# A change to a kernel

A Trainium2 kernel in raw Bass. Each change is traced through the code before it is run; then its result is given, and at the end why.

## The inputs

From the reference program:

~~~python
D_MODEL = 1024
BATCH = 1
SEQ = 512
DEPTH = 1
GRID_W = 64
CTX_LEN = 256
EPS = 1e-6
N_MOD = 6
SSD_EXPAND = 2
D_SSD = SSD_EXPAND * D_MODEL
SSD_HEADDIM = 64
SSD_HEADS = D_SSD // SSD_HEADDIM
SSD_GROUPS = 4
SSD_HPG = SSD_HEADS // SSD_GROUPS
SSD_STATE = 128
SSD_CONV = 3
SSD_CHUNK = 128
D_BC = SSD_GROUPS * SSD_STATE
D_XBC = D_SSD + 2 * D_BC
DT_MIN = 1e-3
DT_MAX = 1e-1
ATT_HEADS = 16
ATT_KV_HEADS = 4
ATT_GROUP = ATT_HEADS // ATT_KV_HEADS
ATT_HEADDIM = 64
WINDOW = 128
ATT_BLOCK = 128
D_Q = ATT_HEADS * ATT_HEADDIM
D_KV = ATT_KV_HEADS * ATT_HEADDIM
ROPE_BASE = 10000.0
D_FF = 2816
FFN_CONV = 3
N_BRANCH = 2
Z0 = 0
XBC0 = Z0 + D_SSD
DT0 = XBC0 + D_XBC
Q0 = DT0 + 2 * SSD_HEADS
K0 = Q0 + D_Q
V0 = K0 + D_KV
G0 = V0 + D_KV
D_IN = G0 + N_BRANCH * D_MODEL
DEPTH_2 = 4
N_MIXERS = 3
N_SGU_LAYERS = (DEPTH_2 + 2) // 3
N_RWKV_LAYERS = (DEPTH_2 + 1) // 3
N_MLA_LAYERS = DEPTH_2 // 3
RMS_EPS = 1e-6
SGU_WIDTH = 2 * D_MODEL
SGU_CHUNK = 128
SGU_GROUPS = 8
MLA_ROPE = 64
def setup_inputs(seed=0):
    out = dict(first_inputs(seed))
    for name, value in second_inputs(seed + 1).items():
        if name != "x":
            out[name + "_2"] = value
    return out
def setup_inputs(seed=0):
    import zlib
    import numpy as np
    out = dict(_drawn_inputs(seed))
    spreads = {}
    factors = {'ctx': 3.501,
     'b_mod': 4.769,
     'norm1_g': 3.985,
     'norm2_g': 3.273,
     'ssd_conv_b': 8.0,
     'ssd_d': 26.944,
     'ssd_norm_g': 6.044,
     'att_sink': 8.0,
     'ffn_conv_b': 8.0,
     'ctx_2': 4.617,
     'c_ctx_2': 2.815,
     'sgu_gain_2': 8.0,
     'sgu_b_s_2': 8.0,
     'rwkv_w_lora1_2': 4.47,
     'rwkv_w_lora2_2': 4.64,
     'rwkv_a0_2': 8.0,
     'rwkv_k_k_2': 8.0,
     'rwkv_k_a_2': 8.0,
     'rwkv_ln_gain_2': 8.0,
     'rwkv_ln_bias_2': 8.0,
     'mla_q_norm_2': 8.0,
     'mla_kv_norm_2': 8.0,
     'mla_w_uq_2': 3.778,
     'mla_qk_gain_q_2': 8.0,
     'mla_qk_gain_k_2': 8.0}
    for name, (base, spread) in spreads.items():
        noise = np.random.default_rng([zlib.crc32(name.encode()), seed]).standard_normal(out[name].shape)
        drawn = base * np.exp(spread * noise) if base else spread * noise
        out[name] = __import__('jax').numpy.asarray(drawn.astype(out[name].dtype))
    for name, factor in factors.items():
        out[name] = (out[name] * factor).astype(out[name].dtype)
    return out
~~~

## The kernel

This version passes the check below. Parts that the changes do not touch are left out, as marked.

~~~python
from contextlib import ExitStack
import concourse.bass as bass
import numpy as np
from concourse import mybir
from concourse.alu_op_type import AluOpType as ALU
F32 = mybir.dt.float32
ACT = mybir.ActivationFunctionType
AX = mybir.AxisListType
P = 128
D = 1024
KD = D // P
TL, TC = 512, 256
# ... lines 13 to 32 left out
CH = 64
BLK = 32
NBLK = 2 * T // CH
NC = T // CH
LORA = 64
MH, NOPE, ROPE, VD = 16, 128, 64, 128
# ... lines 39 to 59 left out
WSLOT = 5120
# ... lines 61 to 69 left out
A_HC = A_HL + KD * TL
A_W = A_HC + KD * TC
# ... lines 72 to 87 left out
        half, lo = f % 32, f % 32 < 16
# ... lines 89 to 116 left out
def prepare(inp):
    g = {n: np.asarray(v) for n, v in inp.items()}
    rows = lambda v: np.broadcast_to(v.reshape(1, -1), (P, v.size))
    half = lambda v: np.concatenate([v, v]).reshape(P, 1)
# ... lines 121 to 175 left out
def prepare2(g, a, ktile):
# ... lines 177 to 187 left out
    both = lambda w: tiles(np.concatenate([w[0], w[1]], 1))
# ... lines 189 to 200 left out
    both = lambda w: np.concatenate([w[0::2], w[1::2]], 3).reshape(MH // 2, P, -1)
    heads = np.zeros((MH, P, Mla.WORDS), np.float32)
# ... lines 203 to 209 left out
class Chip:
# ... lines 211 to 213 left out
        self.psum = ctx.enter_context(nc.psum_tensor("psum", [P, 8, 512], F32))
# ... lines 215 to 225 left out
    def sem(self, name):
        turn = self.n_stages % 2
        num = FIRST_SEM + turn * STAGE_SEMS + self.n_sems[turn]
        self.n_sems[turn] += 1
        assert self.n_sems[turn] <= STAGE_SEMS, name
        with self.nc.semaphore(name, num=num) as handle:
            return handle
# ... lines 233 to 235 left out
    def view(self, at, *shape):
        n = int(np.prod(shape))
        v = self.sbuf[:, at:at + n]
        if len(shape) == 2:
            v = v.rearrange("p (a b) -> p a b", b=shape[1])
        if len(shape) == 3:
            v = v.rearrange("p (a b c) -> p a b c", b=shape[1], c=shape[2])
        return v
    def bank(self, b, n=512, at=0):
        return self.psum[:, b, at:at + n]
# ... lines 246 to 265 left out
        self.chip, self.dram, self.n, self.words = chip, chip.dram[name], n, words
# ... lines 267 to 270 left out
    def view(self, u, *shape):
        return self.chip.view(A_W + self.slot(u) * WSLOT, *shape)
# ... lines 273 to 288 left out
    last = None
    for n, (w, x) in enumerate(pairs):
        last = nc.tensor.matmul(out, w, x, start=(n == 0), stop=(n == len(pairs) - 1))
# ... lines 292 to 300 left out
        self.chip, self.nc = chip, chip.nc
# ... lines 302 to 318 left out
        for at, name in ((A_VEC, "vec"), (A_CONST, "const"), (A_XL, "x_in"), (A_XC, "ctx1_in")):
# ... lines 320 to 356 left out
        self.rows = chip.view(A_WORK, n, 512)[0:2]
        self.cond_ready, self.copied, self.turned = (chip.sem(weights + s) for s in ("_cond", "_copied", "_turned"))
# ... lines 359 to 388 left out
class SideModulation:
# ... lines 390 to 395 left out
        self.chip, self.nc = chip, chip.nc
        self.slot = [chip.view(SIDE + b * D, D) for b in range(self.SLOTS)]
        self.rows = chip.view(SIDE + self.SLOTS * D, 3, D)
        self.banks = chip.psum[:, 6:8].rearrange("p b w -> p (b w)")
        self.sums = chip.view(A_SIDE, self.SLOTS, 2)
# ... lines 401 to 414 left out
    def plan(self, host, i, u):
# ... lines 416 to 424 left out
        before = len(steps[0]) if u == 1 else 0
        earlier = before if kinds[0] == kind else 0
# ... lines 427 to 451 left out
class Norm(Stage):
# ... lines 453 to 458 left out
        at = self.work
# ... lines 460 to 464 left out
    def scalar(self, act):
# ... lines 466 to 472 left out
        done = 0
# ... lines 474 to 479 left out
    def tensor(self, pe):
        done = 0
# ... lines 482 to 573 left out
class Dt(Stage):
# ... lines 575 to 580 left out
        self.decay = chip.view(SSDW + 4 * NT * 64, 64)
# ... lines 582 to 591 left out
    def scalar(self, act):
        biased, expd, decay = self.steps
# ... lines 594 to 598 left out
    def vector(self, dve):
        v = self.nc.vector
        biased, expd, decay = self.steps
# ... lines 602 to 630 left out
class SsdStates(Stage):
# ... lines 632 to 638 left out
        self.state = [chip.view(SSDW + d * D_SSD, 4, 512) for d in range(2)]
        self.weight = chip.view(A_SMALL, 32)
        self.decay = chip.view(A_SMALL + 32, 64)
# ... lines 642 to 678 left out
    def tensor(self, pe):
        t = self.nc.tensor
        ident = self.chip.const("ident")
# ... lines 682 to 726 left out
        self.state = [chip.view(SSDW + (1 + d) * D_SSD, D_SSD) for d in range(2)]
        at = SSDW + 3 * D_SSD
# ... lines 729 to 846 left out
            def out(q):
                dve.wait_ge(self.multiplied, 16 * i + 2 * q + 2)
                for m in range(2):
                    tile = 2 * q + m
                    last = v.scalar_tensor_tensor(self.xbc[:, tile, bass.ds(i * P + 2 * P, P)], self.chunk[:, tile],
                                                  c.vec("ssd_d", tile, 1), self.y_bank(q, m), ALU.mult, ALU.add)
                last.then_inc(self.evac, 1)
# ... lines 854 to 914 left out
class Attention(Stage):
# ... lines 916 to 920 left out
        at = ATT + KD * TL
# ... lines 922 to 957 left out
    def tensor(self, pe):
# ... lines 959 to 998 left out
        for g in range(KV):
            scores(g, 0, range(4))
            pe.drain().then_inc(self.w.used(g % 2), 1)
            for n in range(4):
# ... lines 1003 to 1009 left out
                done = sum([4, 5, 5, 4][:n])
# ... lines 1011 to 1030 left out
    def scalar(self, act):
# ... lines 1032 to 1050 left out
        for g in range(KV):
            context(g, 0, range(4))
            for n in range(4):
# ... lines 1054 to 1064 left out
                done = sum([4, 5, 5, 4][:n])
# ... lines 1066 to 1077 left out
    def vector(self, dve):
        v, c = self.nc.vector, self.chip
        dve.wait_ge(self.tables_in, 32)
        def rotate(g):
            for n in range(3):
                to = self.k[:, TC:T] if n == 0 else self.q[n - 1]
# ... lines 1084 to 1105 left out
        def out(g, n):
            dve.wait_ge(self.summed, 4 * g + n + 1)
            v.tensor_copy(self.y[:, 2 * g:2 * g + 2, P * n:P * n + P], c.bank(6, 2 * P).rearrange("p (m q) -> p m q", q=P)
                          ).then_inc(self.out, 1)
# ... lines 1110 to 1138 left out
        at = ATT + KD * TL
# ... lines 1140 to 1183 left out
    def __init__(self, chip, name, kt, y, gate, y_ctx=None, gate_ctx=None):
# ... lines 1185 to 1227 left out
        self.half = self.kt // 2
# ... lines 1229 to 1235 left out
        at = 0
# ... lines 1237 to 1314 left out
        at = FFN_G + KF * TL
# ... lines 1316 to 1334 left out
        S = StrassenResidual
# ... lines 1336 to 1358 left out
        a, S = self.nc.scalar, StrassenResidual
# ... lines 1360 to 1376 left out
        v, S = self.nc.vector, StrassenResidual
# ... lines 1378 to 1468 left out
        self.sums = chip.view(A_SMALL, 4, nt)
# ... lines 1470 to 1516 left out
        at = SGU_V + KG * T
# ... lines 1518 to 1524 left out
        self.sums = chip.view(A_SMALL, 4, nt)
# ... lines 1526 to 1616 left out
class SguMixSeven(Stage):
# ... lines 1618 to 1626 left out
        at = SGU_V + KG * T
# ... lines 1628 to 1637 left out
        self.sums = chip.view(A_SMALL, 4, 4)
# ... lines 1639 to 1660 left out
        S = StrassenResidual
# ... lines 1662 to 1692 left out
        a, S = self.nc.scalar, StrassenResidual
# ... lines 1694 to 1711 left out
    def vector(self, dve):
        v, S = self.nc.vector, StrassenResidual
# ... lines 1714 to 1732 left out
        v.tensor_reduce(self.total, self.sums.rearrange("p c t -> p t c"), AX.X, ALU.add).then_inc(self.totalled, 1)
# ... lines 1734 to 1769 left out
def sgu_layer(chip, layer, j, nt, side=None):
# ... lines 1771 to 1775 left out
class Project(Stage):
    def __init__(self, chip, name, n, parts, out):
# ... lines 1778 to 1780 left out
        self.copied = chip.sem(name + "_copied")
# ... lines 1782 to 1808 left out
class Mla(Stage):
    WORDS = 8 * NOPE + 6 * 2 * ROPE + 2 * 2 * VD
    def __init__(self, chip):
# ... lines 1812 to 1816 left out
        at = MLAW
# ... lines 1818 to 1843 left out
        (self.tables_in, self.shared, self.raw_q, self.q_squared, self.q_copied, self.q_joined, self.raw_k, self.k_squared,
         self.k_copied, self.k_joined, self.values_out, self.ssq_q, self.ssq_k, self.rooted_q, self.rooted_k, self.scaled,
         self.inverted, self.keyed, self.turned, self.rotated, self.scored, self.peaked, self.exped, self.normed,
         self.p_turned, self.pt_out, self.summed, self.out) = (
            chip.sem("mla_" + n) for n in (
# ... lines 1849 to 1851 left out
    def rows(self, h):
# ... lines 1853 to 1863 left out
    def tensor(self, pe):
        t, c = self.nc.tensor, self.chip
        ones = c.const("ones")
        def queries(h):
# ... lines 1868 to 1910 left out
        def swap(i):
            pe.wait_ge(self.q_copied, 2 * i + 1)
            pe.wait_ge(self.rooted_q, 1 if i == 0 else 2 * i)
            t.matmul(c.bank(7), self.swap, self.qr[i % 2], start=True, stop=True).then_inc(self.turned, 1)
# ... lines 1915 to 1923 left out
        t.matmul(c.bank(7), self.swap, self.k_rope[:, 0:TL], start=True, stop=True).then_inc(self.turned, 1)
# ... lines 1925 to 1969 left out
    def scalar(self, act):
        a, c = self.nc.scalar, self.chip
        act.dma_start(self.tables, c.dram["rope_mla"]).then_inc(self.tables_in, 16)
        def queries(h):
# ... lines 1974 to 2041 left out
    def vector(self, dve):
# ... lines 2043 to 2055 left out
        def rotate(i):
            dve.wait_ge(self.turned, i + 2)
# ... lines 2058 to 2066 left out
        dve.wait_ge(self.turned, 1)
# ... lines 2068 to 2095 left out
class GateO(Stage):
    def __init__(self, chip):
# ... lines 2098 to 2102 left out
        self.activated, self.used = chip.sem("mla_z_activated"), chip.sem("mla_z_used")
# ... lines 2104 to 2128 left out
    both = [(h_lat, TL, 0), (h_ctx, TC, TL)]
# ... lines 2130 to 2141 left out
TERMS = 5
BATCH = 4
BATCHES = NC // BATCH
DECAYS = A_SMALL
LOG_DECAY = float(np.exp(-0.5))
class RwkvFeatures(Stage):
# ... lines 2148 to 2152 left out
    def __init__(self, chip):
# ... lines 2154 to 2157 left out
        at = RWKV
# ... lines 2159 to 2163 left out
        at = A_W + 2 * D
        self.a_sums = {n: chip.view(at + i * self.HALF * P, self.HALF, P) for i, n in enumerate(StrassenResidual.A_SUMS)}
        at = A_W + WSLOT + 2 * D
# ... lines 2167 to 2169 left out
        self.mixed, self.multiplied, self.copied, self.a_ready, self.b_ready, self.summed, self.first, self.added, self.gated, self.out_free = (
            chip.sem("rwkv_" + s) for s in "mixed multiplied copied a_ready b_ready summed first added gated out_free".split())
# ... lines 2172 to 2186 left out
    def bank(self, i):
        return self.chip.bank(i, self.WIDTH)
    def vector(self, dve):
        v, S = self.nc.vector, StrassenResidual
# ... lines 2191 to 2207 left out
        for h, at, n in self.parts:
# ... lines 2209 to 2213 left out
        for h, at, n in self.parts:
# ... lines 2215 to 2250 left out
        S = StrassenResidual
# ... lines 2252 to 2293 left out
        a, S = self.nc.scalar, StrassenResidual
# ... lines 2295 to 2335 left out
class RwkvTerms(Stage):
    def __init__(self, chip):
# ... lines 2338 to 2340 left out
        at = RWKV
        self.starts, self.strict, at = chip.view(at, T), chip.view(at + T, BLK), at + T + BLK
# ... lines 2343 to 2357 left out
        at = A_HL + TERMS * T
        self.rrk, self.products = row(0), row(1)
        at += 2 * T
        self.slice = [chip.view(at + u * 2 * P, 2, P) for u in range(2)]
        assert at + 4 * P <= A_W
        at = A_W + self.w.slot(0) * WSLOT + self.w.words
        self.blocks, at = chip.view(at, NBLK, BLK), at + NBLK * BLK
        self.inverse, self.inverse_t, at = *(chip.view(at + i * BLK * BLK, BLK * BLK)[0:4 * NBLK] for i in range(2)), at + 2 * BLK * BLK
        self.inverse_products = chip.view(at, BLK * BLK // 4)
        assert at + BLK * BLK // 4 <= A_W + self.w.slot(0) * WSLOT + WSLOT
        self.decays = chip.view(DECAYS, KD, 2, NC)
        self.one_minus_ka = chip.view(DECAYS + KD * 2 * NC, KD)
        self.loaded = [chip.sem(f"terms_loaded{u}") for u in range(2)]
# ... lines 2371 to 2374 left out
        self.first_blocks, self.first_inverse = chip.sem("terms_first_blocks"), chip.sem("terms_first_inverse")
        self.block_sums, self.blocks_out, self.pe_waited = (chip.sem("terms_" + n) for n in "block_sums blocks_out pe_waited".split())
        (self.starts_in, self.scaled, self.sliced, self.lora, self.activated, self.raw_done, self.squared,
         self.norm_sum, self.rooted, self.scanned, self.kk_done, self.kd_done, self.directed, self.exped, self.weighted,
         self.bonus_sum, self.done) = (
            chip.sem("terms_" + n) for n in (
# ... lines 2381 to 2388 left out
    def each(self, eng, first, step, last):
        first(0, 0, 0)
        for i in range(0, KD // 2 - 1):
            for u in range(2):
                step(2 * i + u, u, i, True)
        step(KD - 2, 0, KD // 2 - 1, False)
        last(KD - 1, 1, KD // 2 - 1)
    def sync(self, sp):
        d = self.chip.dram
        sp.wait_ge(self.chip.stage_done, 4 * self.index)
        sp.dma_start(self.starts_strict, d["scan_const"][:, 0:T + BLK]).then_inc(self.starts_in, 16)
# ... lines 2400 to 2402 left out
        def store(m, u, i):
            to = d["terms"][3 * m:3 * m + 3]
            width = BATCH * TERMS * CH
            flat = [o.rearrange("p c n e -> p (c n e)").rearrange("p (b w) -> p b w", w=width) for o in self.out[u]]
            sp.wait_ge(self.done, m + 2)
# ... lines 2408 to 2412 left out
            sp.dma_start(to[:, :, 0].rearrange("b p w -> p b w"), flat[0]).then_inc(self.stored[u], 16)
            for b, chunks in enumerate((0, 2, 1)):
                sp.dma_start(to[b, :, 1], flat[1][:, chunks]).then_inc(self.stored[u], 16)
# ... lines 2416 to 2418 left out
        sp.dma_start(self.chip.view(self.masks_at, len(SCAN_MASKS) * CH), d["scan_const"][:, T + BLK:]).then_inc(self.masks_in, 16)
        load(0, 0)
        load(1, 1)
        for m in range(KD):
# ... lines 2423 to 2426 left out
            if m == KD - 2:
                sp.wait_ge(self.stored[0], self.STORED * 2)
                sp.wait_ge(self.bonus_stored[0], 16 * (KD // 2))
                sp.dma_start(self.scan_terms[0], d["terms"][0].rearrange("p d w -> p (d w)")).then_inc(self.first_terms, 16)
# ... lines 2431 to 2433 left out
    def store_blocks(self, sp, m):
        blocks = self.chip.dram["blocks"][m].rearrange("(q k) (i c) -> q i k c", q=4, c=BLK)
        for q in range(4):
            sp.dma_start(blocks[q], self.blocks[BLK * q:BLK * q + BLK]).then_inc(self.blocks_stored, 16)
    def gpsimd(self, pool):
# ... lines 2439 to 2442 left out
        def cut(m, u):
            g.tensor_copy(self.slice[u].rearrange("p q e -> p (q e)"), one(lora2, m)).then_inc(self.sliced, 1)
# ... lines 2445 to 2482 left out
    def tensor(self, pe):
# ... lines 2484 to 2488 left out
        def lora(m, u):
            pe.wait_ge(self.sliced, m + 1)
            for q in range(2):
                for d in range(2):
# ... lines 2493 to 2496 left out
                    hs = slice(LORA * d, LORA * d + LORA)
                    halves(self.lora_bank(q, d), self.slice[u][hs, q], self.mids[hs, q]).then_inc(self.lora, 1)
        def norm(m):
            pe.wait_ge(self.squared, m + 1)
            pe.wait_ge(self.done, m + 1)
# ... lines 2502 to 2510 left out
        def blocks(m, u):
            pe.wait_ge(self.done, m + 2)
            pe.sem_inc(self.pe_waited, 1)
            for d, (row, col) in enumerate(((0, 2), (2, 0))):
                o = self.out[u][d]
                for c in range(NC):
                    for r in range(2):
                        for h in range(2):
                            hs, rows, cols = slice(CH * h, CH * h + CH), CH * h + BLK * r, BLK * (NC * d + c)
# ... lines 2520 to 2522 left out
        def step(m, u, i, more):
            first(m + 1, 1 - u, i)
            pe.wait_ge(self.activated, 4 * m + 7)
            pe.sem_inc(self.pe_waited, 1)
            blocks(m, u)
# ... lines 2528 to 2530 left out
    def scalar(self, act):
# ... lines 2532 to 2536 left out
        def factors(m, u, i):
# ... lines 2538 to 2544 left out
            act.wait_ge(self.done, m + 1)
# ... lines 2546 to 2554 left out
        def terms(m, u, i):
            act.wait_ge(self.stored[u], self.STORED * i + self.STORED)
            by_chunk = lambda x: x.rearrange("p (c e) -> p c e", e=CH)
            for d in range(2):
# ... lines 2559 to 2564 left out
                a.activation(one(self.decays, m)[:, d], whole, ACT.Exp, scale=-LOG_DECAY).then_inc(self.exped, 1)
# ... lines 2566 to 2568 left out
        def step(m, u, i, more):
            terms(m, u, i)
            factors(m + 1, 1 - u, i + u)
        self.each(act, factors, step, terms)
    def vector(self, dve):
        v = self.nc.vector
        by_chunk = lambda x: x.rearrange("p (c e) -> p c e", e=CH)
        dve.sem_inc(self.done, 1)
# ... lines 2577 to 2596 left out
        def terms(m, u, i):
# ... lines 2598 to 2610 left out
            dve.drain().then_inc(self.done, 1)
# ... lines 2612 to 2616 left out
        def step(m, u, i, more):
            terms(m, u, i)
            factors(m + 1, 1 - u, i + u)
            blocks(m, u, i)
# ... lines 2621 to 2627 left out
HEAD = [slice(CH * h, CH * h + CH) for h in range(2)]
PARTS = 5
LOAD = 2 * BATCH * TERMS * CH // PARTS
class RwkvScan(Stage):
    def __init__(self, chip, before):
        super().__init__(chip)
        self.before = before
        self.masks_at = before.masks_at
        at = RWKV + T + BLK + 8 * T
        self.terms = before.scan_terms + [chip.view(at, 2 * BATCH * TERMS * CH)]
        at += 2 * BATCH * TERMS * CH
        single = lambda i: [chip.view(at + (2 * i + d) * BATCH * CH, BATCH, CH) for d in range(2)]
        self.qa, self.a = (single(i) for i in range(2))
        self.v = [single(i) for i in range(2, 2 + BATCHES)]
        at += (4 + 2 * BATCHES) * BATCH * CH
        double = lambda i: [chip.view(at + (2 * i + d) * BATCH * 2 * CH, BATCH, 2, CH) for d in range(2)]
        self.p_lg, self.mb_b, self.mg_g, self.w, self.nh_h = (double(i) for i in range(5))
        at += 10 * BATCH * 2 * CH
# ... lines 2646 to 2653 stand in the diff
        at += 2 * NBLK * CH
        row = lambda: chip.view(at, T)
        self.bonus, at = row(), at + T
        self.gate, at = row(), at + T
# ... lines 2658 to 2663 stand in the diff
        self.y = chip.view(Y_RWKV, KD * NC, CH)
        self.decays = chip.view(DECAYS, KD * 2 * NC)
        (self.zeroed, self.blank, self.landed, self.ready, self.taken, self.inverse_ready, self.inverse_stored) = (
            chip.sem("scan_" + n) for n in "zeroed blank landed ready taken inverse_ready inverse_stored".split())
        self.masks_in = before.masks_in
        (self.mean_sum, self.centred, self.squared, self.var_sum, self.rooted, self.scaled, self.output_in) = (
            chip.sem("scan_" + n) for n in "mean_sum centred squared var_sum rooted scaled output_in".split())
        self.blocks_in = [chip.sem(f"scan_blocks_in{u}") for u in range(2)]
        self.inverse_in = [chip.sem(f"scan_inverse_in{u}") for u in range(2)]
        (self.sums, self.evacuated, self.copied, self.token_sums, self.tokens_out, self.z_sums, self.z_out, self.tt_sums, self.tt_out,
         self.w_sums, self.w_out, self.corrected, self.a_ready,
         self.state_ready, self.state_sums, self.y_sums, self.y_added, self.made) = (
# ... lines 2676 to 2681 stand in the diff
        make(0, 0, 0, None)
        for n in range(1, KD * BATCHES):
            make(n, n // BATCHES, n % BATCHES, (n - 1, (n - 1) // BATCHES, (n - 1) % BATCHES))
        alone(KD * BATCHES - 1, KD - 1, BATCHES - 1)
    CHUNK = ((0, 0), (4, 8), (8, 4))
    def source(self, pos, d):
        return self.terms[pos].rearrange("p (d c n e) -> p d c n e", d=2, n=TERMS, e=CH)[:, d]
    def of_pass(self, x, m, pos, d):
        first = NC * d + self.CHUNK[pos][d]
        return x[m % 2][:, first:first + BATCH]
    def bank(self, d, b):
        return self.chip.bank(3 * d + b)
    def slots(self, d, b, n):
        return self.chip.bank(3 * d + b, BATCH * n * CH).rearrange("p (c n e) -> p c n e", n=n, e=CH)
    def half(self, d, b, i):
        return self.chip.bank(3 * d + b, BATCH * CH, BATCH * CH * i).rearrange("p (c e) -> p c e", e=CH)
    def narrow(self, d, b):
        return self.chip.bank(3 * d + b, BATCH * BLK).rearrange("p (c e) -> p c e", e=BLK)
    def rows(self, h, half):
        return slice(CH * h + BLK * half, CH * h + BLK * half + BLK)
    def cols(self, half):
        return slice(BLK * half, BLK * half + BLK)
    def row(self, m):
        return self.chip.view(Y_RWKV, KD, T)[:, m]
    def row_half(self, i):
        return slice(T // 2 * i, T // 2 * i + T // 2)
# ... lines 2708 to 2722 stand in the diff
            src = d["terms"][3 * m + b].rearrange("p d w -> p (d w)")
            for part in range(PARTS):
                w = slice(part * LOAD, part * LOAD + LOAD)
# ... lines 2726 to 2731 stand in the diff
                sp.wait_ge(b4.inverse_stored, 32)
                sp.wait_ge(self.blank, 1)
            else:
                if m == 1:
                    sp.wait_ge(self.zeroed, 1)
                sp.wait_ge(self.inverse_ready, m)
                sp.dma_start(d["inverse"][m, 0], self.x[u]).then_inc(self.inverse_stored, 16)
                sp.dma_start(d["inverse"][m, 1], self.xt[u]).then_inc(self.inverse_stored, 16)
                sp.wait_ge(self.inverse_stored, 32 * m)
            back = [d["inverse"][m, i].rearrange("(q k) (i c) -> q i k c", q=4, c=BLK) for i in range(2)]
# ... lines 2742 to 2755 stand in the diff
        b4.store_blocks(sp, KD - 1)
        for u in range(2):
            sp.wait_ge(b4.stored[u], b4.STORED * (KD // 2) + b4.STORED)
        blocks(1)
        terms(0, 2)
        for m in range(1, KD):
            if m + 1 < KD:
                blocks(m + 1)
            terms(m, 0)
# ... lines 2765 to 2767 left out
    def gpsimd(self, pool):
        g = self.nc.gpsimd
        for u in range(2):
            pool.wait_ge(self.before.stored[u], self.before.STORED * (KD // 2) + self.before.STORED)
        g.memset(self.tt[1], 0.0)
        g.memset(self.y, 0.0)
        pool.drain().then_inc(self.zeroed, 1)
# ... lines 2775 to 2788 left out
        for u in range(2):
            pool.wait_ge(self.before.bonus_stored[u], 16 * (KD // 2))
        output_load(0)
        for m in range(1, KD):
# ... lines 2793 to 2795 left out
            substitute(pool, g, x, products, 1, BLK - 1)
            g.tensor_copy(*transposed(self.xt[m % 2], x))
            pool.drain().then_inc(self.inverse_ready, 1)
            if m >= 3:
                output(m - 3)
        for m in range(KD - 3, KD):
            output(m)
    def tensor(self, pe):
        t = self.nc.tensor
# ... lines 2805 to 2849 stand in the diff
                wait(self.inverse_in[m % 2], self.INVERSE_IN * (m // 2) + self.INVERSE_IN)
            inverse = [[self.of_pass(x, m, pos, d) for d in range(2)] for x in (self.t, self.tt)]
            for d in range(2):
                wait(self.evacuated[d], 2 * n + 1)
            for s in range(BATCH):
                for h in range(2):
                    for d in range(2):
                        rows = self.rows(h, d)
# ... lines 2858 to 2862 left out
            for d in range(2):
                wait(self.z_out[d], n + 1)
                wait(self.copied[d], n + 1)
            for s in range(BATCH):
                for h in range(2):
                    for d in range(2):
                        rows = self.rows(h, 1 - d)
# ... lines 2870 to 2874 left out
            if m > 0 and pos == 2:
                variance(m - 1)
            if past:
                step(*past, 3)
            if m > 0 and pos == 1:
                wait(self.centred, m)
            if m > 0 and pos == 2:
                wait(self.rooted, m)
# ... lines 2883 to 2888 stand in the diff
                each(flat(self.slots(d, 2, 2)), lambda s: self.w[d][:, s, 1], flat(self.mb_b[d])).then_inc(self.corrected[d], 1)
                each(flat(self.slots(d, 0, 2)), lambda s: self.w[d][:, s, 0], flat(self.mb_b[d])).then_inc(self.corrected[d], 1)
        def sums(x):
            for i in range(2):
                last = t.matmul(self.row_sum(i), self.chip.const("pair_ones"), x[:, self.row_half(i)], start=True, stop=True)
            return last
        def mean(m):
            for d in range(2):
                wait(self.y_added[d], 3 * m + 4)
            sums(self.row(m)).then_inc(self.mean_sum, 1)
        def variance(m):
            wait(self.squared, m + 1)
            sums(self.squares).then_inc(self.var_sum, 1)
        def step(n, m, pos, s):
            v = self.v[pos]
            if s == 0:
                for d in range(2):
                    wait(self.y_added[d], n + 1)
                    wait(self.a_ready[d], 2 * n + 2)
            for d in range(2):
                wait(self.state_ready[d], 13 * m + 4 * pos + s + 1)
# ... lines 2910 to 2923 stand in the diff
    def scalar(self, act):
        a = self.nc.scalar
        copy = lambda to, of: a.activation(to, of, ACT.Copy)
        def make(n, m, pos, past):
            v = self.v[pos]
            for d in range(2):
                act.wait_ge(self.sums[d], 3 * n + 3)
                copy(self.p_lg[d][:, :, 0], self.half(d, 2, 0))
                copy(v[d], self.half(d, 2, 1)).then_inc(self.copied[d], 1)
            for d in range(2):
                act.wait_ge(self.token_sums[d], n + 1)
# ... lines 2935 to 2939 left out
            for d in range(2):
                act.wait_ge(self.tt_sums[d], n + 1)
                for h in range(2):
                    rows = self.rows(h, d)
# ... lines 2944 to 2949 left out
            for d in range(2):
                act.wait_ge(self.w_sums[d], n + 1)
                copy(self.w[d], self.slots(d, 1, 2)).then_inc(self.w_out[d], 1)
# ... lines 2953 to 2964 left out
    def vector(self, dve):
        v = self.nc.vector
        add, mult, sub = ALU.add, ALU.mult, ALU.subtract
# ... lines 2968 to 2970 left out
        for d in range(2):
            dve.sem_inc(self.y_added[d], 1)
            dve.sem_inc(self.made[d], 1)
        dve.wait_ge(self.masks_in, 16)
        after, before = ("lo", "up"), ("up", "lo")
        def make(n, m, pos, past):
            if past:
                begin(*past)
            for d in range(2):
                dve.wait_ge(self.sums[d], 3 * n + 1)
                v.tensor_tensor(self.p_lg[d][:, :, 1], self.half(d, 1, 0), self.mask(after[d]), mult)
                v.tensor_tensor(self.mg_g[d][:, :, 0], self.half(d, 1, 1), self.mask(before[d] + "_diag"), mult)
            for d in range(2):
                dve.wait_ge(self.sums[d], 3 * n + 2)
                lbt = self.slots(d, 0, 2)
                v.tensor_scalar(self.lbt[d], lbt[:, :, 0, self.cols(1 - d)], -1.0, None, mult).then_inc(self.evacuated[d], 1)
                v.tensor_tensor(self.mb_b[d][:, :, 0], lbt[:, :, 1], self.mask(before[d] + "_diag"), mult).then_inc(self.evacuated[d], 1)
# ... lines 2988 to 2995 left out
            if m > 1 and pos == 0:
                reciprocal(1)
            if m > 1 and pos == 1:
                scale(m - 2)
            for d in range(2):
                x = self.source(pos, d)
                c1, c2 = self.slots(d, 0, 2), self.slots(d, 2, 2)
                dve.wait_ge(self.tokens_out[d], n + 1)
# ... lines 3004 to 3036 stand in the diff
            for i in range(2):
                half = y[:, self.row_half(i)]
                last = v.scalar_tensor_tensor(half, self.row_sum(i), -1.0 / RW, half, mult, add)
            last.then_inc(self.centred, 1)
        def reciprocal(i):
            half = self.row_half(i)
# ... lines 3043 to 3045 left out
            dve.drain()
            v.tensor_tensor(y, y, self.inv, mult)
            dve.drain()
            v.tensor_scalar(y, y, self.chip.vec("ln_gain", m, 1), self.chip.vec("ln_bias", m, 1), mult, add).then_inc(self.scaled, 1)
        def alone(n, m, pos):
            begin(n, m, pos)
# ... lines 3052 to 3057 stand in the diff
            reciprocal(0)
            reciprocal(1)
            scale(m)
        self.passes(make, alone)
def rwkv_layer(chip, layer):
    y = chip.view(Y_RWKV, KD, T)
    gate = modulated(chip, layer, 2)
    norm, features, terms = norm2(chip, layer, True), RwkvFeatures(chip), RwkvTerms(chip)
# ... lines 3066 to 3070 left out
        chip = Chip(nc, dram, ctx)
        stages = (stages_of or all_stages)(chip)
        assert [stage.index for stage in stages] == list(range(len(stages)))
# ... lines 3074 to 3123 left out
~~~

## The check

Each version is built for the chip and then run in the instruction-level simulator with its race detector on. The run must end, and the outputs must be finite and agree with the reference within bounds. A version can fail by a data race, a semaphore race, a deadlock, NaN or inf, wrong values, a read of memory that it has not written, or a refusal by the build. The simulator fills memory that was never written with NaN and refuses most reads of bytes that still belong to an earlier tile.

## Change 1, to the kernel above

~~~diff
--- before.py
+++ after.py
@@ -2646,8 +2646,6 @@
         narrow = lambda i: [chip.view(at + (2 * i + d) * BATCH * BLK, BATCH, BLK) for d in range(2)]
         self.lbt, self.z = narrow(0), narrow(1)
         at += 4 * BATCH * BLK
-        self.state = [chip.view(at + 2 * d * CH, 2, CH) for d in range(2)]
-        at += 4 * CH
         self.t = [chip.view(at + u * NBLK * BLK, NBLK, BLK) for u in range(2)]
         at += 2 * NBLK * BLK
         self.tt = [chip.view(at + u * NBLK * CH, NBLK, CH) for u in range(2)]
@@ -2658,6 +2656,13 @@
         self.squares, at = row(), at + T
         self.inv, at = row(), at + T
         assert at <= self.masks_at, at
+        at = A_W + WSLOT + D + 2 * BLK * BLK
+        self.queries = [chip.view(at + b * BATCH * CH, BATCH, CH) for b in range(BATCHES)]
+        at += BATCHES * BATCH * CH
+        self.decays_turned, at = chip.view(at, KD, NC), at + KD * NC
+        self.state = [chip.view(at + d * 2 * BATCH * CH, 2 * BATCH, CH) for d in range(2)]
+        at += 4 * BATCH * CH
+        assert at <= A_W + 2 * WSLOT, at
         assert D + 2 * BLK * BLK <= WSLOT
         block = lambda u, i: chip.view(A_W + u * WSLOT + D + i * BLK * BLK, BLK * BLK)[0:4 * NBLK]
         self.x, self.xt = ([block(u, i) for u in range(2)] for i in range(2))
@@ -2676,6 +2681,7 @@
             [chip.sem(f"scan{d}_{n}") for d in range(2)] for n in (
                 "sums evacuated copied token_sums tokens_out z_sums z_out tt_sums tt_out w_sums w_out corrected a_ready "
                 "state_ready state_sums y_sums y_added made").split())
+        self.turned_in = chip.sem("scan_turned_in")
     def mask(self, name):
         return across(self.chip.view(self.masks_at + SCAN_MASKS.index(name) * CH, CH), BATCH)
     def passes(self, make, alone):
@@ -2708,15 +2714,23 @@
     def row_sum(self, i):
         return self.chip.bank(3 * i + 1, T // 2)
     def y_sum(self, s, d):
-        return self.chip.bank(6, CH, BATCH * CH * d + CH * self.step(s, d))
+        return self.chip.bank(6 + d, CH, CH * self.step(s, d))
     def new(self, s, d):
-        return self.chip.bank(7, CH, CH * d)
+        return self.chip.bank(6, CH, BATCH * CH + CH * d)
+    def state_at(self, n, s, d):
+        i = BATCH * n + s
+        return self.state[d][:, i % (2 * BATCH)]
     def step(self, s, d):
         return s if d == 0 else BATCH - 1 - s
     INVERSE_IN = 12 * 16
     def sync(self, sp):
         d, b4 = self.chip.dram, self.before
         sp.wait_ge(self.chip.stage_done, 4 * self.index)
+        def turned(m, b):
+            sp.wait_ge(self.turned_in, 32 * (3 * m + b) + 32)
+            q = d["terms"][3 * m + b, :, 1].rearrange("p (c n e) -> p c n e", n=TERMS, e=CH)[:, :, 1]
+            for h in range(2):
+                sp.dma_start(self.queries[b][HEAD[h]], q[HEAD[1 - h]]).then_inc(self.turned_in, 16)
         def terms(m, b):
             sp.wait_ge(self.taken, 3 * m + b + 1)
             sp.wait_ge(b4.stored[m % 2], b4.STORED * (m // 2) + 2 * b4.STORED)
@@ -2726,6 +2740,7 @@
                 sp.dma_start(self.terms[b][:, w], src[:, w]).then_inc(self.landed, 16)
                 sp.wait_ge(self.landed, (48 * m + 16 * b - 16) * PARTS + 16 * part + 16)
             sp.sem_inc(self.ready, 1)
+            turned(m, b)
         def inverse(m):
             u = m % 2
             if m == 0:
@@ -2742,14 +2757,18 @@
             for way in range(2):
                 chunks = slice(NC * way, NC * way + NC)
                 for q in range(4):
-                    to = slice(BLK * q, BLK * q + BLK)
+                    at = q ^ 2 * way
+                    to = slice(BLK * at, BLK * at + BLK)
                     if q % 2 == way:
                         sp.dma_start(self.t[u][to, chunks], back[way][q, :, chunks]).then_inc(self.inverse_in[u], 16)
                     sp.dma_start(self.tt[u][to, chunks, self.cols(q % 2)], back[1 - way][q, :, chunks]).then_inc(self.inverse_in[u], 16)
         def blocks(m):
             sp.wait_ge(b4.blocks_stored, b4.BLOCKS_STORED * m + 2 * b4.BLOCKS_STORED)
             sp.dma_start(self.x[m % 2], d["blocks"][m]).then_inc(self.blocks_in[m % 2], 16)
+        for h in range(2):
+            sp.dma_start(self.decays_turned[HEAD[h]], b4.decays[HEAD[1 - h], :, 1]).then_inc(self.turned_in, 16)
         inverse(0)
+        turned(0, 0)
         for u in range(2):
             sp.wait_ge(b4.bonus_stored[u], 16 * (KD // 2))
         terms(0, 1)
@@ -2805,45 +2824,49 @@
         wait = pe.wait_ge
         wait(self.masks_in, 16)
         ident = self.chip.view(self.masks_at + SCAN_MASKS.index("ident64") * CH, CH)
-        def heads(out, lhs, rhs, start=True, stop=True):
-            for hs in HEAD:
-                last = t.matmul(out[hs], lhs[hs], rhs[hs], start=start, stop=stop)
+        def heads(out, lhs, rhs, turned=0, start=True, stop=True):
+            for h in range(2):
+                rows = HEAD[h]
+                last = t.matmul(out[HEAD[h ^ turned]], lhs[rows], rhs[rows], start=start, stop=stop)
             return last
         def each(out, lhs, rhs):
             for s in range(BATCH):
                 last = heads(out(s), lhs(s), rhs(s))
             return last
+        def corners(out, lhs, rhs, done=None):
+            for s in range(BATCH):
+                last = [heads(out(d)(s), lhs(d)(s), rhs(d)(s), turned=d) for d in range(2)]
+            if done is not None:
+                for d in range(2):
+                    last[d].then_inc(done[d], 1)
         flat = lambda x: lambda s: x[:, s].rearrange("p n e -> p (n e)")
         at = lambda x: lambda s: x[:, s]
-        id64 = lambda s: ident
+        id64 = lambda d: lambda s: ident
         def make(n, m, pos, past):
             if n == 0:
                 wait(self.before.first_terms, 16)
             else:
                 wait(self.ready, n)
+            x = [self.source(pos, d) for d in range(2)]
+            term = lambda i: lambda d: lambda s: x[d][:, s, i]
+            half = lambda b, i: lambda d: at(self.half(d, b, i))
+            pq = lambda d: lambda s: x[d][:, s, 0:2].rearrange("p n e -> p (n e)")
+            if past:
+                for d in range(2):
+                    wait(self.w_out[d], n)
+            corners(half(1, 0), term(0), term(3))
+            corners(half(1, 1), term(3), term(1), self.sums)
             for d in range(2):
-                x = self.source(pos, d)
-                term = lambda i: lambda s: x[:, s, i]
-                if past:
-                    wait(self.w_out[d], n)
-                each(at(self.half(d, 1, 0)), term(0), term(3))
-                each(at(self.half(d, 1, 1)), term(3), term(1)).then_inc(self.sums[d], 1)
-            for d in range(2):
-                x = self.source(pos, d)
-                pq = lambda s: x[:, s, 0:2].rearrange("p n e -> p (n e)")
-                term = lambda i: lambda s: x[:, s, i]
                 wait(self.made[d], n + 1)
-                each(flat(self.slots(d, 0, 2)), term(2), pq).then_inc(self.sums[d], 1)
-                each(at(self.half(d, 2, 0)), term(0), id64)
-                each(at(self.half(d, 2, 1)), term(4), id64).then_inc(self.sums[d], 1)
+            corners(lambda d: flat(self.slots(d, 0, 2)), term(2), pq, self.sums)
+            corners(half(2, 0), term(0), id64)
+            corners(half(2, 1), term(4), id64, self.sums)
             if past:
                 step(*past, 0)
             for d in range(2):
-                x = self.source(pos, d)
-                term = lambda i: lambda s: x[:, s, i]
                 wait(self.evacuated[d], 2 * n + 2)
-                each(at(self.half(d, 0, 0)), term(2), id64)
-                each(at(self.half(d, 0, 1)), term(3), id64).then_inc(self.token_sums[d], 1)
+            corners(half(0, 0), term(2), id64)
+            corners(half(0, 1), term(3), id64, self.token_sums)
             if past:
                 step(*past, 1)
             if pos == 0:
@@ -2883,6 +2906,8 @@
             for d in range(2):
                 wait(self.tt_out[d], n + 1)
                 each(flat(self.slots(d, 1, 2)), at(inverse[1][d]), flat(self.p_lg[d])).then_inc(self.w_sums[d], 1)
+            if past:
+                outputs(*past)
             for d in range(2):
                 wait(self.tokens_out[d], n + 1)
                 wait(self.w_out[d], n + 1)
@@ -2910,14 +2935,24 @@
             for d in range(2):
                 c = self.step(s, d)
                 heads(self.new(s, d), self.nh_h[d][:, c, 1], v[d][:, c], stop=False)
-                heads(self.new(s, d), self.a[d][:, c], self.state[d][:, s % 2], start=False).then_inc(self.state_sums[d], 1)
+                heads(self.new(s, d), self.a[d][:, c], self.state_at(n, s, d), start=False).then_inc(self.state_sums[d], 1)
+        def outputs(n, m, pos):
+            v = self.v[pos]
             for d in range(2):
-                c = self.step(s, d)
-                heads(self.y_sum(s, d), v[d][:, c], self.nh_h[d][:, c, 0], stop=False)
-                heads(self.y_sum(s, d), self.state[d][:, s % 2], self.qa[d][:, c], start=False).then_inc(self.y_sums[d], 1)
+                wait(self.state_ready[d], 13 * m + 4 * pos + BATCH + 1)
+            for s in range(BATCH):
+                for d in range(2):
+                    c = self.step(s, d)
+                    heads(self.y_sum(s, d), v[d][:, c], self.nh_h[d][:, c, 0], turned=d, stop=False)
+                for d in range(2):
+                    c = self.step(s, d)
+                    last = heads(self.y_sum(s, d), self.state_at(n, s, d), self.qa[d][:, c], turned=d, start=False)
+                    if s + 1 == BATCH:
+                        last.then_inc(self.y_sums[d], 1)
         def alone(*past):
             for s in range(BATCH):
                 step(*past, s)
+            outputs(*past)
             mean(KD - 1)
             variance(KD - 1)
         self.passes(make, alone)
@@ -3004,33 +3039,38 @@
                 dve.wait_ge(self.corrected[d], 2 * n + 1)
                 v.tensor_tensor(self.nh_h[d], self.mg_g[d], c2, sub).then_inc(self.a_ready[d], 1)
                 dve.wait_ge(self.corrected[d], 2 * n + 2)
-                v.tensor_tensor(self.qa[d], x[:, :, 1], c1[:, :, 0], sub)
+                if d == 1:
+                    dve.wait_ge(self.turned_in, 32 * n + 64)
+                v.tensor_tensor(self.qa[d], x[:, :, 1] if d == 0 else self.queries[pos], c1[:, :, 0], sub)
                 v.tensor_tensor(self.a[d], self.mask("ident64"), c1[:, :, 1], sub)
                 dve.drain().then_inc(self.a_ready[d], 1)
                 dve.sem_inc(self.made[d], 1)
             dve.sem_inc(self.taken, 1)
+            if past:
+                add_outputs(*past)
         def begin(n, m, pos):
             if pos == 0:
                 for d in range(2):
-                    v.memset(self.state[d][:, 0], 0.0)
+                    v.memset(self.state_at(n, 0, d), 0.0)
                     dve.drain().then_inc(self.state_ready[d], 1)
         def step(n, m, pos, s):
             dve.drain()
             for d in range(2):
                 dve.wait_ge(self.state_sums[d], 4 * n + s + 1)
             for d in range(2):
-                at = m * (2 * NC) + NC * d + self.step(s, d) + self.CHUNK[pos][d]
-                v.tensor_scalar(self.state[d][:, 1 - s % 2], self.new(s, d), self.decays[:, at:at + 1], None, mult
+                at = self.step(s, d) + self.CHUNK[pos][d]
+                decay = (self.before.decays[:, m, 0] if d == 0 else self.decays_turned[:, m])[:, at:at + 1]
+                v.tensor_scalar(self.state_at(n, s + 1, d), self.new(s, d), decay, None, mult
                                 ).then_inc(self.state_ready[d], 1)
-            if s + 1 == BATCH:
-                if n == 0:
-                    dve.wait_ge(self.zeroed, 1)
-                for d in range(2):
-                    dve.wait_ge(self.y_sums[d], 4 * n + 4)
-                for d in range(2):
-                    y = self.y[:, m * NC + self.CHUNK[pos][d]:m * NC + self.CHUNK[pos][d] + BATCH]
-                    v.tensor_tensor(y, y, self.chip.bank(6, BATCH * CH, BATCH * CH * d).rearrange("p (c e) -> p c e", e=CH), add).then_inc(self.y_added[d], 1)
-                    dve.drain()
+        def add_outputs(n, m, pos):
+            if n == 0:
+                dve.wait_ge(self.zeroed, 1)
+            for d in range(2):
+                dve.wait_ge(self.y_sums[d], n + 1)
+            for d in range(2):
+                y = self.y[:, m * NC + self.CHUNK[pos][d]:m * NC + self.CHUNK[pos][d] + BATCH]
+                v.tensor_tensor(y, y, self.chip.bank(6 + d, BATCH * CH).rearrange("p (c e) -> p c e", e=CH), add).then_inc(self.y_added[d], 1)
+                dve.drain()
         def centre(m):
             y = self.row(m)
             dve.wait_ge(self.mean_sum, m + 1)
@@ -3052,6 +3092,7 @@
             reciprocal(1)
             for s in range(BATCH):
                 step(n, m, pos, s)
+            add_outputs(n, m, pos)
             centre(m)
             scale(m - 1)
             dve.wait_ge(self.rooted, m + 1)
~~~

### Trace

1. Hunks in order.
   - The state moves out of the RWKV area, so `t`, `tt` and the rows shift down 256 words.
   - `queries`, `decays_turned` and an 8-deep `state` per direction go into slot 1 of A_W.
   - Semaphore `turned_in` is added.
   - `y_sum` goes to bank 6+d and `new` to bank 6, columns 256-383. `state_at` is added.
   - SP gains `turned(m, b)`, the decay DMAs and a swapped partition target `q ^ 2 * way`.
   - PE gains `turned` in `heads`, plus `corners`, and the y matmuls become `outputs`.
   - DVE reads `queries` and turned decays. The y add becomes `add_outputs`.

2. Space. NC=12, NBLK=24, BATCHES=3. The start is A_W+5120+1024+2048 = A_W+8192 words. Queries 3·256 end at 8960, decays 8·12 at 9056, states 2·512 at 10080. The bound is 10240, so the sum fits with 160 words (640 bytes) spare. `x[1]` and `xt[1]` occupy 6144..8192, so they touch but do not overlap.

3. Do the shifted `t[0]` and `tt[0]` meet data still being stored? From RWKV+6944, `narrow` ends at 17696. `t[0]` was 17952..18720 and is now 17696..18464. `tt[0]` was 19488..21024 and is now 19232..20768. The new ranges lie inside the old span of state, t and tt[0]. Only the 256 words of old state and the tail of old `t[1]` are written earlier than before. The previous stage's compute is behind `stage_done`. Bonus buffer 0 is guarded before the load into `scan_terms[0]`, which places it elsewhere. The `out` addresses are left out. A direction's `out` is 3840 words, so it would hardly fit in those gaps without also meeting old `t[0]` or `tt[0]`. No printed line shows a clash.

4. Could slot 1 hold live bytes of RwkvTerms? Its `blocks` and `inverse` sit in `self.w.slot(0)`, whose value is left out. If it were 1, the decay DMA would precede the wait on `b4.inverse_stored`. In that case `blocks(1)` into `x[1]` (slot words 1024..3072) would follow `store_blocks(sp, KD - 1)` directly, and a lora2 of about 2048 words would put the blocks on top of it. As arguments for slot 0 these are not conclusive, and the value stays open. The address of the pool's `products` is left out too.

5. Turned layout. For d=1 `out[HEAD[h ^ 1]]` takes rows HEAD[h], so head 0 lands on partitions 64-127.
   - All first products, v, p and tokens of d=1 are swapped. Masks and `ident64` are used alike on both halves, and DVE took only the raw query from `x`.
   - That query now comes from `q[HEAD[1 - h]]`, shape [64,4,64], matching `queries[b][HEAD[h]]`.
   - `t` and `tt` quarters: way 1, q=0 goes to 2 and q=3 goes to 1. The half bit is kept while the head flips.
   - The decay source `b4.decays[HEAD[1 - h], :, 1]` is [64,8,12], and the index `step + CHUNK` is at most 11.
   - `outputs` uses turned=d with swapped v, state and qa, so y returns to natural head order.
   
   The values agree with the old ones.

6. Are the matmuls legal? K=64 at rows 0 or 64 and output at partition 0 or 64 are quadrant starts. The Trainium skill's TensorE page takes the row tile from the operands and the column tile from the output, so a (0,64) tile is allowed. In `corners` and `outputs` the two directions write banks 3d+b, or 6 and 7, which are distinct. Two row tiles do not target one bank quadrant within a corners run.

7. Counts on `turned_in`. The decays give 32. `turned(0, 0)` waits 32 and reaches 64; `turned(0, 1)` waits 64 and reaches 96. DVE waits `32 * n + 64`: 64 at n=0, 96 at n=1, 800 at n=23. The total is 32+24·32 = 800. Each pair starts only after the former pair is full, so no partial sum can meet a wait. The decays are covered by the first wait of 64, and the first decay use is in `make` n=1.

8. DRAM source of `turned(0, 0)`: SP waited `self.stored[0], self.STORED * 2` in the previous stage before loading the same `terms[0]`. Later ones follow the `b4.stored` wait in `terms`. Overwriting of `queries[b]`: `terms` waits `taken` 3m+b+1. With n-2 passes taken at pass n, this needs three initial increments (left out, but the old term loads rely on the same count). `taken` comes after the drain that follows qa.

9. `corners` semaphores: `sums[d]` still rises three times a pass, `token_sums` once. `last` holds both directions from s=3. The waits on `w_out`, `made` and `evacuated` are for both d before either bank is written. None depends on matmuls issued later. `id64` now takes d; its printed uses all match.

10. State slots. Pass n uses (4n+s)%8: n=0 reads 0..3, step 3 writes 4; n=1 reads 4..7 and step 3 writes 0. Is slot 0 still read by `outputs(0)`? DVE runs step(1,3) in make(2), after `add_outputs(0)` in make(1) waited `y_sums` 1. Closed. The memset at pos 0 (n=3, slot 4) overwrites the unused result of step(2,3). Its last reader, `outputs(1)`, is finished by then.

11. `state_ready`: at m=0, pos 0 there is one memset and four steps, so 5, and `outputs` waits 0+0+4+1 = 5. At n=23: 13·7+8+5 = 104, and 8·13 = 104. That wait also ends DVE's reads of `new` in bank 6 before y is written there. In the other direction, does PE write `new` in bank 6 while DVE adds y from it? `step` at s=0 waits `self.y_added[d], n + 1` for both d, which with the initial 1 covers `add_outputs(n-1)`. Closed.

12. Accumulation bits in bank 6. For each direction `new` does start then accumulate before the next start. y at each s starts bank 6 and bank 7, then accumulates both. The start of the next s clears bits only after the group is complete. The PSUM page's warning about two open groups is not met.

13. Reuse of nh_h, qa and v. DVE overwrites `nh_h` after `corrected` 2n+1, whose matmuls follow `outputs(past)` on PE; the TensorE page says matmuls complete in program order. v[pos] is next written three passes later.

14. Deadlock. PE `outputs(past)` waits for DVE step 3, which must stand in the left-out part before the `tokens_out` waits. `add_outputs` waits on matmuls issued before `corrected`. `mean(m-1)` needs `y_added` 3m+1. Its call is left out; the nearby `wait(self.centred, m)` at pos 1 places it in pass 3m+1, after `add_outputs(3m-1)`. In `alone`, the mean waits 25 = 1+24, and DVE adds before `centre`. The loops close.

15. `y_sums` falls from 4 to 1 a pass, and the DVE wait becomes n+1. One more semaphore meets an assert on STAGE_SEMS, whose value is not shown.

16. No printed line yields a fault. The riskiest access is `new` sharing bank 6 with y of d=0, closed by the waits on `state_ready` +5 and on `y_added` n+1. Residual doubt lies in the unseen occupants of slot 1, the shifted area and the semaphore limit. The forecast is that the version passes.

Verdict before the run: it passes the check (chance of passing: 82 in 100).

### Result

The version passed the check. It also gave the right result on a Trainium2 chip.

## Why change 1 passed

A near version failed with a data race:

~~~text
PsumBankConflict: PSUM bank conflict (core 0): DVE READ(psum) and the earlier PE WRITE(psum) both use PSUM bank 6, partitions 0-31, and nothing orders them: the earlier instruction is PE instruction #6429 and engine DVE is only synchronized with PE instructions through #6424.
Prior Instruction I-9684 :  PE Matmult out=[dt.float32@psum_set+3072:[[4096, 64], [1, 64]]] in=[dt.float32@sbuf_set+36066:[[53200, 64], [1, 64]], dt.float32@sbuf_set+44258:[[53200, 64], [1, 64]]] start_tensor_calc=False stop_tensor_calc=True tile_size=(64, 64) tile_position=(0, 0) 
[cut]
~~~

From that version to this one (the hunks that bear on the fault; 3 others are left out):

~~~diff
--- before.py
+++ after.py
@@ -2663,4 +2661,6 @@
         at += BATCHES * BATCH * CH
         self.decays_turned, at = chip.view(at, KD, NC), at + KD * NC
+        self.state = [chip.view(at + d * 2 * BATCH * CH, 2 * BATCH, CH) for d in range(2)]
+        at += 4 * BATCH * CH
         assert at <= A_W + 2 * WSLOT, at
         assert D + 2 * BLK * BLK <= WSLOT
@@ -2718,4 +2718,7 @@
     def new(self, s, d):
         return self.chip.bank(6, CH, BATCH * CH + CH * d)
+    def state_at(self, n, s, d):
+        i = BATCH * n + s
+        return self.state[d][:, i % (2 * BATCH)]
     def step(self, s, d):
         return s if d == 0 else BATCH - 1 - s
@@ -2904,4 +2907,6 @@
                 wait(self.tt_out[d], n + 1)
                 each(flat(self.slots(d, 1, 2)), at(inverse[1][d]), flat(self.p_lg[d])).then_inc(self.w_sums[d], 1)
+            if past:
+                outputs(*past)
             for d in range(2):
                 wait(self.tokens_out[d], n + 1)
@@ -2928,15 +2933,25 @@
             for d in range(2):
                 wait(self.state_ready[d], 13 * m + 4 * pos + s + 1)
-            c = [self.step(s, d) for d in range(2)]
             for d in range(2):
-                heads(self.new(s, d), self.nh_h[d][:, c[d], 1], v[d][:, c[d]], stop=False)
-                heads(self.new(s, d), self.a[d][:, c[d]], self.state[d][:, s % 2], start=False).then_inc(self.state_sums[d], 1)
+                c = self.step(s, d)
+                heads(self.new(s, d), self.nh_h[d][:, c, 1], v[d][:, c], stop=False)
+                heads(self.new(s, d), self.a[d][:, c], self.state_at(n, s, d), start=False).then_inc(self.state_sums[d], 1)
+        def outputs(n, m, pos):
+            v = self.v[pos]
             for d in range(2):
-                heads(self.y_sum(s, d), v[d][:, c[d]], self.nh_h[d][:, c[d], 0], turned=d, stop=False)
-            for d in range(2):
-                heads(self.y_sum(s, d), self.state[d][:, s % 2], self.qa[d][:, c[d]], turned=d, start=False).then_inc(self.y_sums[d], 1)
+                wait(self.state_ready[d], 13 * m + 4 * pos + BATCH + 1)
+            for s in range(BATCH):
+                for d in range(2):
+                    c = self.step(s, d)
+                    heads(self.y_sum(s, d), v[d][:, c], self.nh_h[d][:, c, 0], turned=d, stop=False)
+                for d in range(2):
+                    c = self.step(s, d)
+                    last = heads(self.y_sum(s, d), self.state_at(n, s, d), self.qa[d][:, c], turned=d, start=False)
+                    if s + 1 == BATCH:
+                        last.then_inc(self.y_sums[d], 1)
         def alone(*past):
             for s in range(BATCH):
                 step(*past, s)
+            outputs(*past)
             mean(KD - 1)
             variance(KD - 1)
@@ -3032,8 +3047,10 @@
                 dve.sem_inc(self.made[d], 1)
             dve.sem_inc(self.taken, 1)
+            if past:
+                add_outputs(*past)
         def begin(n, m, pos):
             if pos == 0:
                 for d in range(2):
-                    v.memset(self.state[d][:, 0], 0.0)
+                    v.memset(self.state_at(n, 0, d), 0.0)
                     dve.drain().then_inc(self.state_ready[d], 1)
         def step(n, m, pos, s):
@@ -3044,15 +3061,15 @@
                 at = self.step(s, d) + self.CHUNK[pos][d]
                 decay = (self.before.decays[:, m, 0] if d == 0 else self.decays_turned[:, m])[:, at:at + 1]
-                v.tensor_scalar(self.state[d][:, 1 - s % 2], self.new(s, d), decay, None, mult
+                v.tensor_scalar(self.state_at(n, s + 1, d), self.new(s, d), decay, None, mult
                                 ).then_inc(self.state_ready[d], 1)
-            if s + 1 == BATCH:
-                if n == 0:
-                    dve.wait_ge(self.zeroed, 1)
-                for d in range(2):
-                    dve.wait_ge(self.y_sums[d], 4 * n + 4)
-                for d in range(2):
-                    y = self.y[:, m * NC + self.CHUNK[pos][d]:m * NC + self.CHUNK[pos][d] + BATCH]
-                    v.tensor_tensor(y, y, self.chip.bank(6 + d, BATCH * CH).rearrange("p (c e) -> p c e", e=CH), add).then_inc(self.y_added[d], 1)
-                    dve.drain()
+        def add_outputs(n, m, pos):
+            if n == 0:
+                dve.wait_ge(self.zeroed, 1)
+            for d in range(2):
+                dve.wait_ge(self.y_sums[d], n + 1)
+            for d in range(2):
+                y = self.y[:, m * NC + self.CHUNK[pos][d]:m * NC + self.CHUNK[pos][d] + BATCH]
+                v.tensor_tensor(y, y, self.chip.bank(6 + d, BATCH * CH).rearrange("p (c e) -> p c e", e=CH), add).then_inc(self.y_added[d], 1)
+                dve.drain()
         def centre(m):
             y = self.row(m)
@@ -3076,4 +3093,5 @@
             for s in range(BATCH):
                 step(n, m, pos, s)
+            add_outputs(n, m, pos)
             centre(m)
             scale(m - 1)
~~~

The Trainium skill's PSUM page forbids two engines on one bank and quadrant at once, even at disjoint columns. `new` now sits in `bank(6, CH, BATCH * CH + CH * d)`, beside direction 0's y sums. Before the change `new` had bank 7 and y had bank 6.

In the near version, PE followed the `state_sums` increments with y matmuls into bank 6 at once. Those increments also released DVE to read `new` there. The message fits: psum_set+3072 is bank 6, column 0 (6·512). If the numbering counts these matmuls, #6424 is direction 1's last `new` matmul. Two v matmuls per direction follow, so #6429 is direction 0's first state matmul for y, with start False and stop True. The DVE read is likely the `v.tensor_scalar` on `self.new(s, d)`.

This version moves y into `outputs`, which first waits `state_ready` at `13 * m + 4 * pos + BATCH + 1`. For n=0 that is 5: one memset and four scaled reads of `new`. DVE has then left bank 6. The opposite order, the y read against the next `new`, is held by `wait(self.y_added[d], n + 1)`. Since y is computed late, the eight state slots must keep each old state, and `add_outputs` waiting `y_sums` n+1 precedes their reuse.

The trace in hindsight. The forecast was right. Step 11 decided it: it closed both directions of bank 6 sharing, with `state_ready` 5 and 104 and `y_added` n+1, and step 16 named that access as the riskiest. The near run fails at exactly that access. The recounts hold: 10080 of 10240 words, `turned_in` 800, state slots modulo 8, and 25 = 1+24 for the last mean. One detail of step 4 is false: by `block(u, i)`, `x[1]` is slot words 1024..2048, and 2048..3072 is `xt[1]`. With about 2048 words of lora2 before them, the blocks would begin at 2048, so `blocks(1)` into `x[1]` would not meet them and that argument for slot 0 fails.

Steps 3 and 4 rested on unseen `out` addresses and an unseen `self.w.slot(0)`. Step 8 rested on unseen initial `taken` increments, step 14 on the unseen `mean` call and DVE step 3, and step 15 on STAGE_SEMS. The pass shows that no fault came of these in the build and the simulator, but not which slot `self.w.slot(0)` is; the chip run adds only a right result.

To carry over. When two results are put in one PSUM bank and quadrant, even at disjoint columns, check that each engine's write is ordered with the other engine's reads of either result, whichever comes first. A semaphore that releases the reader does not hold back the writer's next matmul.
